# A change to a kernel

A Trainium2 kernel in Tile. Each change is traced through the code before it is run; then its result is given, and at the end why.

## The inputs

From the reference program:

~~~python
D_MODEL = 2048
BATCH = 1
SEQ = 256
DEPTH = 2
ML_HEADS = 4
ML_DIM = D_MODEL // 16
ML_WIDTH = ML_HEADS * ML_DIM
ML_CONV = 3
FORGET_BIAS_LO = 3.0
FORGET_BIAS_HI = 6.0
NEG_INIT = -1e30
RET_HEADS = 4
RET_QK = D_MODEL // 32
RET_V = D_MODEL // 16
RET_WIDTH = RET_HEADS * RET_V
RET_DECAY_BASE = 5.0
MLA_HEADS = 8
MLA_NOPE = D_MODEL // 16
ROPE_DIM = D_MODEL // 32
MLA_V = D_MODEL // 16
MLA_Q_RANK = D_MODEL // 4
MLA_KV_RANK = D_MODEL // 8
MLA_WIDTH = MLA_HEADS * MLA_V
MIX_WIDTH = ML_WIDTH + RET_WIDTH + MLA_WIDTH
IN_SIZES = (ML_WIDTH, ML_WIDTH, ML_WIDTH, ML_WIDTH, 4 * ML_HEADS,
            RET_HEADS * RET_QK, RET_HEADS * RET_QK, RET_WIDTH, RET_WIDTH,
            MLA_Q_RANK, MLA_KV_RANK, ROPE_DIM)
IN_WIDTH = sum(IN_SIZES)
D_FF = 4 * D_MODEL
CHUNK = 128
Q_BLOCK = 128
ROPE_THETA = 10000.0
EPS = 1e-6
kernel_name = 'hybrid_mlstm_retention_mla_encoder'
_drawn_inputs = setup_inputs
def setup_inputs(seed: int = 0) -> dict:
    key = jax.random.key(seed)
    ks = jax.random.split(key, 20)
    def nrm(k, shape, scale):
        return jax.random.normal(k, shape, jnp.float32) * scale
    def gain(k, shape):
        return 1.0 + 0.02 * jax.random.normal(k, shape, jnp.float32)
    x = nrm(ks[0], (BATCH, SEQ, D_MODEL), 1.0)
    positions = (jax.random.randint(ks[1], (BATCH, 1), 0, 1024, dtype=jnp.int32)
                 + jnp.arange(SEQ, dtype=jnp.int32)[None, :]).astype(jnp.int32)
    forget = jnp.linspace(FORGET_BIAS_LO, FORGET_BIAS_HI, ML_HEADS, dtype=jnp.float32)
    zeros = jnp.zeros((ML_HEADS,), jnp.float32)
    b_gates = jnp.concatenate([zeros, forget, zeros, forget])[None, :] + nrm(ks[2], (DEPTH, 4 * ML_HEADS), 0.1)
    return {
        'x': x,
        'positions': positions,
        'g_mix': gain(ks[3], (DEPTH, D_MODEL)),
        'w_in': nrm(ks[4], (DEPTH, D_MODEL, IN_WIDTH), D_MODEL ** -0.5),
        'b_gates': b_gates,
        'w_conv': nrm(ks[5], (DEPTH, ML_CONV, 2 * ML_WIDTH), ML_CONV ** -0.5),
        'g_ml_out': gain(ks[6], (DEPTH, ML_WIDTH)),
        'g_ret_out': gain(ks[7], (DEPTH, RET_WIDTH)),
        'g_q_norm': gain(ks[8], (DEPTH, MLA_Q_RANK)),
        'w_q_up': nrm(ks[9], (DEPTH, MLA_Q_RANK, MLA_HEADS * (MLA_NOPE + ROPE_DIM)), MLA_Q_RANK ** -0.5),
        'g_kv_norm': gain(ks[10], (DEPTH, MLA_KV_RANK)),
        'w_kv_up': nrm(ks[11], (DEPTH, MLA_KV_RANK, MLA_HEADS * (MLA_NOPE + MLA_V)), MLA_KV_RANK ** -0.5),
        'w_out': nrm(ks[12], (DEPTH, MIX_WIDTH, D_MODEL), MIX_WIDTH ** -0.5),
        'g_ffn': gain(ks[13], (DEPTH, D_MODEL)),
        'w_ff1': nrm(ks[14], (DEPTH, D_MODEL, D_FF), D_MODEL ** -0.5),
        'w_ff2': nrm(ks[15], (DEPTH, D_FF, D_MODEL), D_FF ** -0.5),
        'g_final': gain(ks[16], (D_MODEL,)),
    }
def setup_inputs(seed=0):
    import zlib
    import numpy as np
    out = dict(_drawn_inputs(seed))
    spreads = {}
    factors = {'g_mix': 2.853,
     'g_ml_out': 32.978,
     'g_ret_out': 7.621,
     'g_q_norm': 8.0,
     'g_kv_norm': 8.0,
     'g_final': 24.76,
     'g_ffn': 4.563}
    for name, (base, spread) in spreads.items():
        noise = np.random.default_rng([zlib.crc32(name.encode()), seed]).standard_normal(out[name].shape)
        drawn = base * np.exp(spread * noise) if base else spread * noise
        out[name] = jnp.asarray(drawn.astype(out[name].dtype))
    for name, factor in factors.items():
        out[name] = (out[name] * factor).astype(out[name].dtype)
    return out
~~~

## The kernel

This version passes the check below. Parts that the changes do not touch are left out, as marked.

~~~python
import math
from contextlib import ExitStack
import numpy as np
import concourse.bass as bass
import concourse.tile as tile
from concourse import mybir
from concourse._compat import with_exitstack
F32 = mybir.dt.float32
F32R = mybir.dt.float32r
I32 = mybir.dt.int32
AF = mybir.ActivationFunctionType
ALU = mybir.AluOpType
AX = mybir.AxisListType
PSUM = bass.MemoryType.PSUM
P = 128
S = 256
D = 2048
DEPTH = 2
KT = D // P
IN_W = 4432
FF = 4 * D
NGRP = 8
CH = 1024
EPS = 1e-6
NEG = -1e30
ML_SCALE = 128 ** -0.5
MLA_SCALE = 192 ** -0.5
NRAW = 4
NHL = 4
C_MASK = 0
C_DEC = 256
C_SC = 768
C_FREQ = 784
C_W = 816
G_MIX, G_FFN, G_ML, G_RET, G_Q, G_KV, W_CONV, B_GATE, PAR_W = 0, 16, 32, 36, 40, 44, 46, 70, 86
def weight_plan():
    plan = []
    def nat(key, l, mat, kts, c0, w):
        per = max(1, CH // w)
        if not plan:
            kts0, kts = kts[:2], kts[2:]
            chunks = [([k], c0, w) for k in kts0]
        else:
            chunks = []
        chunks += [(kts[i:i + per], c0, w) for i in range(0, len(kts), per)]
        plan.append((key, l, mat, chunks))
    def stat(key, l, mat, kts, tiles):
        per = CH // P
        pairs = [(t, k) for t in tiles for k in kts]
        chunks = [pairs[i:i + per] for i in range(0, len(pairs), per)]
        plan.append((key, l, mat, chunks))
    k16 = list(range(16))
    kout = [8, 9, 10, 11, 12, 13, 14, 15, 0, 1, 2, 3, 4, 5, 6, 7]
    for l in range(DEPTH):
        nat("c_q", l, "w_in", k16, 1024, 512)
        nat("c_kv", l, "w_in", k16, 1536, 336)
        nat("r_qk", l, "w_in", k16, 1872, 512)
        for h in range(0, 8, 4):
            stat(("kn", h), l, "w_kv_up", [0, 1], [h, h + 1, h + 2, h + 3])
        for b in range(2):
            nat(("v", b), l, "w_kv_up", [0, 1], 1024 + 512 * b, 512)
        for h in range(0, 8, 2):
            stat(("qn", h), l, "w_q_up", [0, 1, 2, 3], [h, h + 1])
        nat("qr", l, "w_q_up", [0, 1, 2, 3], 1024, 512)
        nat("r_v", l, "w_in", k16, 2896, 512)
        stat("ml_q", l, "w_in", k16, [0, 1, 2, 3])
        stat("ml_k", l, "w_in", k16, [4, 5, 6, 7])
        nat("ml_v", l, "w_in", k16, 2384, 512)
        nat("ml_o", l, "w_in", k16, 3408, 512)
        nat("r_g", l, "w_in", k16, 3920, 512)
        for part, kk in (("a", kout[:8]), ("b", kout[8:])):
            for b in range(2):
                nat(("out" + part, b), l, "w_out", kk, 512 * b, 512)
        for b in range(2, 4):
            nat(("out", b), l, "w_out", kout, 512 * b, 512)
        def ff1(g, i):
            f = g * 8 + 2 * i
            if g == 0 and i == 0:
                for half in range(2):
                    for t in range(2):
                        stat(("ff1", f + t, half), l, "w_ff1", k16[8 * half:8 * half + 8], [f + t])
            else:
                stat(("ff1", f), l, "w_ff1", k16, [f, f + 1])
        def ff2(g, b):
            nat(("ff2", g, b), l, "w_ff2", [g * 8 + i for i in range(8)], 512 * b, 512)
        for i in range(4):
            ff1(0, i)
        for g in range(NGRP):
            for i in range(4):
                if g + 1 < NGRP:
                    ff1(g + 1, i)
                ff2(g, i)
    return plan
def chunk_width(chunk):
    if isinstance(chunk, tuple):
        return len(chunk[0]) * chunk[2]
    return len(chunk) * P
def in_columns():
    r = np.arange
    return np.concatenate([
        r(0, 1024), r(3600, 4112), r(4112, 4432), r(2048, 2064), r(2064, 2576),
        r(1024, 1536), r(2576, 3088), r(1536, 2048), r(3088, 3600)])
def q_up_columns():
    c = np.arange(1536).reshape(8, 192)
    return np.concatenate([c[:, :128].reshape(-1), c[:, 128:].reshape(-1)])
def kv_up_columns():
    c = np.arange(2048).reshape(8, 256)
    return np.concatenate([c[:, :128].reshape(-1), c[:, 128:].reshape(-1)])
def lay_out_weights(inputs):
    mats = {}
    for l in range(DEPTH):
        mats["w_in", l] = np.asarray(inputs["w_in"])[l][:, in_columns()]
        mats["w_q_up", l] = np.asarray(inputs["w_q_up"])[l][:, q_up_columns()]
        mats["w_kv_up", l] = np.asarray(inputs["w_kv_up"])[l][:, kv_up_columns()]
        for n in ("w_out", "w_ff1", "w_ff2"):
            mats[n, l] = np.asarray(inputs[n])[l]
    plan = weight_plan()
    total = sum(P * chunk_width(c) for _, _, _, cs in plan for c in cs)
    flat = np.empty(total, np.float32)
    off = 0
    for _, l, mat, chunks in plan:
        m = mats[mat, l].reshape(-1, P, mats[mat, l].shape[1])
        for c in chunks:
            w = chunk_width(c)
            dst = flat[off:off + P * w].reshape(P, w)
            if isinstance(c, tuple):
                kts, c0, cw = c
                for i, k in enumerate(kts):
                    dst[:, i * cw:(i + 1) * cw] = m[k][:, c0:c0 + cw]
            else:
                for i, (t, k) in enumerate(c):
                    dst[:, i * P:(i + 1) * P] = m[k][:, t * P:(t + 1) * P]
            off += P * w
    return flat
def constants():
    c = np.zeros((P, C_W), np.float64)
    s = np.arange(P)[:, None]
    l = np.arange(P)[None, :]
    fwd = np.where(s <= l, 0.0, NEG)
    bwd = np.where(s >= l, 0.0, NEG)
    c[:, C_MASK:C_MASK + 256] = np.concatenate([fwd, bwd], axis=1)
    gam = np.float32(1.0) - np.exp2(np.float32(-5.0) - np.arange(4, dtype=np.float32))
    lg = np.log(gam.astype(np.float64)).astype(np.float32).astype(np.float64)
    lr = lg[::-1]
    i = np.arange(P, dtype=np.float64)
    for h in range(4):
        dec = (np.where(s <= l, np.exp(np.where(s <= l, l - s, 0) * lg[h]), 0.0)
               + np.where(s >= l, np.exp(np.where(s >= l, s - l, 0) * lr[h]), 0.0))
        c[:, C_DEC + h * P:C_DEC + (h + 1) * P] = dec * 0.125
        c[:, C_SC + h] = np.exp((128 - i) * lr[h])
        c[:, C_SC + 4 + h] = np.exp((127 - i) * lg[h]) * 0.125
        c[:, C_SC + 8 + h] = np.exp((i + 1) * lg[h])
        c[:, C_SC + 12 + h] = np.exp(i * lr[h]) * 0.125
    c[:, C_FREQ:C_FREQ + 32] = (10000.0 ** (-np.arange(32) / 32.0))[None, :]
    return c.astype(np.float32)
def lay_out_params(inputs):
    out = np.empty((P, P + DEPTH * PAR_W), np.float32)
    out[:, :P] = np.eye(P, dtype=np.float32)
    for l in range(DEPTH):
        def cols(name):
            return np.asarray(inputs[name])[l].reshape(-1, P).T
        o = out[:, P + l * PAR_W:P + (l + 1) * PAR_W]
        o[:, G_MIX:G_MIX + 16] = cols("g_mix")
        o[:, G_FFN:G_FFN + 16] = cols("g_ffn")
        o[:, G_ML:G_ML + 4] = cols("g_ml_out")
        o[:, G_RET:G_RET + 4] = cols("g_ret_out")
        o[:, G_Q:G_Q + 4] = cols("g_q_norm")
        o[:, G_KV:G_KV + 2] = cols("g_kv_norm")
        wc = np.asarray(inputs["w_conv"])[l].reshape(3, 8, P)
        o[:, W_CONV:W_CONV + 24] = wc.transpose(2, 1, 0).reshape(P, 24)
        o[:, B_GATE:B_GATE + 16] = np.asarray(inputs["b_gates"])[l][None, :]
    return out
class Stream:
    def __init__(self, nc, pool, w, plan):
        self.nc, self.pool, self.w = nc, pool, w
        self.sizes = [chunk_width(c) for _, _, _, cs in plan for c in cs]
        self.offs = np.concatenate([[0], np.cumsum([P * s for s in self.sizes])]).tolist()
        self.raw, self.parts = {}, {}
        self.nload = self.nprep = 0
    def load(self, upto):
        while self.nload < min(upto, len(self.sizes)):
            i = self.nload
            f = self.sizes[i]
            t = self.pool.tile([P, CH], F32, name=f"wraw{i}", tag="wraw", bufs=NRAW)
            self.nc.sync.dma_start(
                out=t[:, :f], in_=self.w[self.offs[i]:self.offs[i + 1]].rearrange("(p f) -> p f", p=P))
            self.raw[i] = t
            self.nload += 1
    def prep(self, upto):
        while self.nprep < min(upto, len(self.sizes)):
            i = self.nprep
            f = self.sizes[i]
            self.load(i + 1)
            raw = self.raw.pop(i)
            hi = self.pool.tile([P, CH], F32R, name=f"whi{i}", tag="whi", bufs=NHL)
            lo = self.pool.tile([P, CH], F32R, name=f"wlo{i}", tag="wlo", bufs=NHL)
            self.nc.scalar.activation(hi[:, :f], raw[:, :f], AF.Copy)
            self.nc.vector.tensor_tensor(lo[:, :f], raw[:, :f], hi[:, :f].bitcast(F32), op=ALU.subtract)
            self.parts[i] = (hi, lo)
            self.nprep += 1
            self.load(i + 1 + NRAW)
    def get(self, i):
        self.prep(i + NHL - 1)
        self.parts.pop(i - 1, None)
        return self.parts[i]
@with_exitstack
def encoder_kernel(ctx: ExitStack, tc: tile.TileContext, xin, posin, w, par, const, gfin, out, dump=None):
    nc = tc.nc
    plan = weight_plan()
    one = ctx.enter_context(tc.tile_pool(name="one", bufs=1))
    wp = ctx.enter_context(tc.tile_pool(name="wp", bufs=4))
    ap = ctx.enter_context(tc.tile_pool(name="ap", bufs=1))
    sp = ctx.enter_context(tc.tile_pool(name="sp", bufs=2))
    pm = ctx.enter_context(tc.tile_pool(name="pm", bufs=4, space=PSUM))
    pside = ctx.enter_context(tc.tile_pool(name="pside", bufs=4, space=PSUM))
    dp = ctx.enter_context(tc.tile_pool(name="dp", bufs=2, space=bass.MemoryType.DRAM))
    ctx.enter_context(tc.manual_schedule())
    V, A, T = nc.vector, nc.scalar, nc.tensor
    ws = Stream(nc, wp, w, plan)
    cst = one.tile([P, C_W], F32, name="cst")
    head = one.tile([P, P + DEPTH * PAR_W], F32, name="head")
    pos = one.tile([P, 2], I32, name="pos")
    xx = one.tile([P, 2, D], F32, name="xx")
    x = [xx[:, t, :] for t in range(2)]
    xT = one.tile([P, KT, 2, S], F32R, name="xT")
    cosf = one.tile([P, 2, 64], F32, name="cosf")
    sinf = one.tile([P, 2, 64], F32, name="sinf")
    ss = one.tile([P, 2, 4], F32, name="ss")
    rs = one.tile([P, 2], F32, name="rs")
    rs2 = one.tile([P, 2], F32, name="rs2")
# ... lines 231 to 241 left out
    warm = sp.tile([P, 512], mybir.dt.bfloat16, name="warm", tag="junk", bufs=1)
    V.memset(warm, 0.0)
    wps = pm.tile([P, 512], F32, name="wps", tag="m")
    for _ in range(8):
        T.matmul(wps, lhsT=warm[:, :P], rhs=warm, start=True, stop=True)
    def bank(name):
        return pside.tile([P, 512], F32, name=name, tag="s")
    def sumsq(src, acc, width):
        junk = sp.tile([P, 512], mybir.dt.bfloat16, name="junk", tag="junk", bufs=1)
        A.activation(junk[:, :width], src, AF.Square, accum_out=acc)
    def rsqrt(dst, src, n, scale):
        nt = sp.tile([P, 3, n], F32, name="nt", tag=f"nt{n}", bufs=2 if n == 2 else 1)
        v, y, a = nt[:, 0, :], nt[:, 1, :], nt[:, 2, :]
        iv = a.bitcast(I32)
        V.tensor_scalar(v, src, scale, EPS, op0=ALU.mult, op1=ALU.add)
        V.tensor_scalar(iv, v.bitcast(I32), 1, None, op0=ALU.arith_shift_right)
        V.tensor_scalar(y.bitcast(I32), iv, -1.0, float(0x5f3759df), op0=ALU.mult, op1=ALU.add)
        for it in range(3):
            yield 1.0
            V.tensor_tensor(a, y, y, op=ALU.mult)
            V.scalar_tensor_tensor(a, a, -0.5, v, op0=ALU.mult, op1=ALU.mult)
            V.scalar_tensor_tensor(dst if it == 2 else y, a, 1.5, y, op0=ALU.add, op1=ALU.mult)
    def split(*items):
        for hi, lo, src, *g in items:
            A.activation(hi, src, AF.Copy, **({"scale": g[0]} if g else {}))
        for hi, lo, src, *g in items:
            if g:
                V.scalar_tensor_tensor(lo, src, g[0], hi.bitcast(F32), op0=ALU.mult, op1=ALU.subtract)
            else:
                V.tensor_tensor(lo, src, hi.bitcast(F32), op=ALU.subtract)
    def tr(dst, src, n=P):
        T.transpose(dst, src, ident[:n, :n])
    def mm(ps, lhsT, rhs, start=True, stop=True):
        T.matmul(ps, lhsT=lhsT, rhs=rhs, start=start, stop=stop)
    side = []
    now = [0.0]
    class Task:
        def __init__(self, gen, after, delay):
            self.gen, self.after, self.delay = gen, after, delay
            self.n, self.done, self.ready = 0, False, None
        def free(self):
            for d in self.after:
                d, n = d if isinstance(d, tuple) else (d, 1 << 30)
                if not d.done and d.n < n:
                    return False
            if self.ready is None:
                self.ready = now[0] + self.delay
            return True
        def step(self):
            try:
                w = next(self.gen)
                self.n += 1
                self.ready = now[0] + (1.0 if w is None else w)
            except StopIteration:
                self.done = True
                side.remove(self)
        def finish(self, n=1 << 30):
            for d in self.after:
                d, m = d if isinstance(d, tuple) else (d, 1 << 30)
                d.finish(m)
            while not self.done and self.n < n:
                self.step()
    def add(gen, after=(), delay=0.0):
        t = Task(gen, list(after), delay)
        side.append(t)
        return t
    def pump(us, most=2):
        now[0] += us
        for t in list(side):
            if most and t.free() and t.ready <= now[0]:
                t.step()
                most -= 1
    def finish(t):
        t.finish()
    chunk_no = [0]
    def nat_steps(chunks, ps, lh, ll, base, first, last):
# ... lines 318 to 333 left out
    def nat(chunks, lh, ll, evac):
        ps = [pm.tile([P, 512], F32, name="pm", tag="m") for _ in range(2)]
        nat_steps(chunks, ps, lh, ll, 0, True, True)
        evac(ps)
    def stat(chunks, kts, rh, rl, dst):
        for c in chunks:
            hi, lo = ws.get(chunk_no[0])
            for i, (t, k) in enumerate(c):
                whi, wlo = hi[:, i * P:(i + 1) * P], lo[:, i * P:(i + 1) * P]
                o = dst(t)
                ha, la = rh(k), rl(k)
                mm(o, whi, ha, k == kts[0], False)
                mm(o, whi, la, False, False)
                mm(o, wlo, ha, False, k == kts[-1])
                if i % 4 == 3:
                    pump(12 * 256 / 2400)
            chunk_no[0] += 1
    xt_task = {}
    def xboth(k):
        if k // 4 in xt_task:
            xt_task[k // 4].finish(1 + k % 4 // 2)
        return xT[:, k, :, :]
    def xh(k):
        return xboth(k)[:, 0, :]
    def xl(k):
        return xboth(k)[:, 1, :]
    def make_xT(b, g0, l, wait):
        for pr in range(2):
            ps = bank("xt")
            for j in range(2):
                k = 4 * b + 2 * pr + j
                for t in range(2):
                    tr(ps[:, j * S + t * P:j * S + (t + 1) * P], x[t][:, k * P:(k + 1) * P])
            k = 4 * b + 2 * pr
            split(*[(xT[:, k + j, 0, :], xT[:, k + j, 1, :], ps[:, j * S:(j + 1) * S],
                     prm[:, l, g0 + k + j:g0 + k + j + 1]) for j in range(2)])
            yield 0.8 if pr == 0 else wait
        for t in range(2):
            sumsq(x[t][:, b * 512:(b + 1) * 512], ss[:, t, b:b + 1], 512)
    def token_scale(square):
        tot = sp.tile([P, 2], F32, name="tot", tag="tot")
# ... lines 375 to 379 left out
        rows = dp.tile([2, P], F32, name="rs_rows")
        rsb = sp.tile([P, 2, P], F32, name="rsb", tag="rsb", bufs=1)
        scale_rows.append(rsb)
        yield 2.4
        nc.scalar.dma_start(out=rows.rearrange("t p -> p t"), in_=rs)
        yield 8.0
        nc.scalar.dma_start(out=rsb, in_=rows.unsqueeze(0).broadcast_to([P, 2, P]))
    def new_xT(b, g0, l, square, wait=0.8):
        xt_task[b] = add(make_xT(b, g0, l, wait), [(xt_task[b - 1], 2)] if b else [])
        if b == 3:
            xt_last[:] = [add(token_scale(square), xt_task.values(), 1.2)]
    xt_last = []
    scale_rows = []
    def rope_tables():
        TWO_PI = 2 * math.pi
        pf = sp.tile([P, 2], F32, name="pf", tag="pf", bufs=1)
        ang = sp.tile([P, 2, 32], F32, name="ang", tag="pT", bufs=1)
        kk = ap.tile([P, 2, 32], F32, name="kk", tag="kr")
        kh = sp.tile([P, 2, 32], F32, name="kh", tag="rp1", bufs=1)
# ... lines 399 to 412 left out
        for _ in range(4):
            m, e = math.frexp(rem)
            q = math.ldexp(math.floor(m * 2 ** 11) / 2 ** 11, e)
            parts.append(q)
            rem -= q
        for q in parts:
# ... lines 419 to 430 left out
    def rope(dst, src, t, n):
        t1 = sp.tile([P, 512], F32, name="rp1", tag="rp1", bufs=1)[:, :n * 64]
        t2 = ap.tile([P, 512], F32, name="rp2", tag="sgx")[:, :n * 64]
# ... lines 434 to 443 left out
    def hflat(tl):
        return tl.rearrange("p a b -> p (a b)")
    def layer(l):
        g = prm[:, l, :]
        L = {}
        def ev_cq(ps):
            L["cq"] = ap.tile([P, 2, 512], F32, name="cq", tag="nat", bufs=2)
            L["sq"] = sp.tile([P, 2, 2], F32, name="sq", tag="sq", bufs=1)
            for t in range(2):
                A.activation(L["cq"][:, t, :], ps[t], AF.Copy, scale=rs[:, t:t + 1])
                sumsq(L["cq"][:, t, :], L["sq"][:, 0, t:t + 1], 512)
        def cq_task():
            cq = L["cq"]
            L["chi"] = ap.tile([P, 6, S], F32R, name="chi", tag="hhi", bufs=2)
            L["clo"] = ap.tile([P, 6, S], F32R, name="clo", tag="hlo", bufs=2)
            r = sp.tile([P, 2], F32, name="rcq", tag="rcq", bufs=1)
# ... lines 460 to 462 left out
            yield 5.0
            for pr in range(2):
                ps = bank("cqt")
                for j in range(2):
                    k = 2 * pr + j
                    for t in range(2):
                        tr(ps[:, j * S + t * P:j * S + (t + 1) * P], cq[:, t, k * P:(k + 1) * P])
                split(*[(L["chi"][:, k, :], L["clo"][:, k, :], ps[:, (k % 2) * S:(k % 2 + 1) * S],
                         g[:, G_Q + k:G_Q + k + 1]) for k in (2 * pr, 2 * pr + 1)])
                yield 1.5
        def ev_ckv(ps):
            L["ckv"] = ap.tile([P, 2, 512], F32, name="ckv", tag="nat", bufs=2)
            L["gt"] = sp.tile([P, 2, 16], F32, name="gt", tag="gt", bufs=1)
            for t in range(2):
                A.activation(L["ckv"][:, t, :320], ps[t][:, :320], AF.Copy, scale=rs[:, t:t + 1])
                V.scalar_tensor_tensor(L["gt"][:, t, :], ps[t][:, 320:336], rs[:, t:t + 1],
                                       g[:, B_GATE:B_GATE + 16], op0=ALU.mult, op1=ALU.add)
                sumsq(L["ckv"][:, t, :256], L["sq"][:, 1, t:t + 1], 256)
        def ckv_task():
            ckv = L["ckv"]
            r = sp.tile([P, 2], F32, name="rckv", tag="rckv", bufs=1)
# ... lines 484 to 494 left out
            kr = ap.tile([P, 2, P], F32, name="kr", tag="kr")
            krh = L["krh"] = ap.tile([P, S], F32R, name="krh", tag="krh")
            krl = L["krl"] = ap.tile([P, S], F32R, name="krl", tag="krl")
# ... lines 498 to 506 left out
        def qr_task():
            qr = L["qr"]
            qd = ap.tile([P, 2, 8, 2, 64], F32, name="qd", tag="hlo", bufs=2)
# ... lines 510 to 514 left out
            qrT = L["qrT"] = ap.tile([P, 8, S], F32R, name="qrT", tag="hhi", bufs=2)
            for pr in range(4):
                ps = bank("qrt")
                for j in range(2):
                    for t in range(2):
                        tr(ps[:, j * S + t * P:j * S + (t + 1) * P],
                           qd[:, t, 2 * pr + j, :, :].rearrange("p i c -> p (i c)"))
                o = hflat(qrT[:, 2 * pr:2 * pr + 2, :])
                A.activation(o, ps, AF.Copy)
                V.tensor_tensor(o[64:128, :], ps[64:128, :], o[64:128, :].bitcast(F32), op=ALU.subtract)
                yield 1.2
        def mla_head(h):
            qT, kT, qrT, krh, krl, v = L["qT"], L["kT"], L["qrT"], L["krh"], L["krl"], L["v"]
            if h == 0:
                L["y1"] = (ap.tile([P, 8, S], F32R, name="yhi1", tag="hhi", bufs=2),
                           ap.tile([P, 8, S], F32R, name="ylo1", tag="hlo", bufs=2))
            yhi, ylo = L["y1"]
            ps = bank("sc")
            for t in range(2):
                tk = slice(t * P, (t + 1) * P)
                o = ps[:, t * S:(t + 1) * S]
                mm(o, qT[:, h, tk], kT[:, h, :], True, False)
                mm(o, qrT[:, h, tk], krh, False, False)
                mm(o, qrT[0:64, h, tk], krl[0:64, :], False, True)
            mx = sp.tile([P, 4], F32, name="mx", tag="mx")
            sm = sp.tile([P, 4], F32, name="sm", tag="sm")
            V.tensor_reduce(mx[:, 0:2], ps.rearrange("p (t k) -> p t k", t=2), axis=AX.X, op=ALU.max)
            V.tensor_scalar(mx[:, 2:4], mx[:, 0:2], -MLA_SCALE, None, op0=ALU.mult)
            yield 1.2
            pr = sp.tile([P, 2, S], F32, name="pr", tag="pr")
            for t in range(2):
                A.activation(pr[:, t, :], ps[:, t * S:(t + 1) * S], AF.Exp, scale=MLA_SCALE,
                             bias=mx[:, 2 + t:3 + t], accum_out=sm[:, t:t + 1])
            yield 1.2
            V.reciprocal(sm[:, 2:4], sm[:, 0:2])
            for t in range(2):
                V.tensor_scalar(pr[:, t, :], pr[:, t, :], sm[:, 2 + t:3 + t], None, op0=ALU.mult)
            yield 2.4
            ps = bank("pt")
            for k in range(2):
                for t in range(2):
                    tr(ps[:, k * S + t * P:k * S + (t + 1) * P], pr[:, t, k * P:(k + 1) * P])
            pT = sp.tile([P, 2, S], F32, name="pT", tag="pT", bufs=1)
            A.activation(hflat(pT), ps, AF.Copy)
            yield 1.2
            ps = bank("o")
            for k in range(2):
                mm(ps[:, :S], v[:, k, h * P:(h + 1) * P], pT[:, k, :], k == 0, k == 1)
            split((yhi[:, h, :], ylo[:, h, :], ps[:, :S]))
        def gate_task():
# ... lines 565 to 571 left out
            R = lambda n, w, tag: ap.tile([4, w], F32, name=n, tag=tag)
# ... lines 573 to 591 left out
            def seg(tl, d, ch):
                a = tl[:, d * S + ch * P:d * S + (ch + 1) * P]
                return a if d == 0 else a[:, ::-1]
# ... lines 595 to 606 left out
            sc = sp.tile([4, 4], F32, name="gsc", tag="gsc", bufs=1)
# ... lines 608 to 620 left out
            L["Mx"] = dp.tile([4, 512], F32, name="mx_rows")
# ... lines 622 to 631 left out
            L["col"] = sp.tile([P, 40], F32, name="col", tag="col", bufs=1)
            V.tensor_copy(L["col"], ps[:, :40])
        def ev_qk(i, pr, ps):
            if "mt" not in L:
                L["mt"] = ap.tile([P, 2, 4, S], F32, name="mt", tag="hlo", bufs=2)
            V.tensor_tensor(L["mt"][:, i, 2 * pr:2 * pr + 2, :], ps.rearrange("p (a b) -> p a b", a=2),
                            hflat(scale_rows[-1]).unsqueeze(1).broadcast_to([P, 2, S]), op=ALU.mult)
        def conv_task(i):
            xt = L["mt"][:, i]
            o = ap.tile([P, 4, S], F32, name="mqk", tag=f"mqk{i}")
            L["mT", i] = o
            for h in range(4):
                wc = g[:, W_CONV + (4 * i + h) * 3:W_CONV + (4 * i + h) * 3 + 3]
                oh, xh_ = o[:, h, :], xt[:, h, :]
                V.tensor_scalar(oh, xh_, wc[:, 1:2], None, op0=ALU.mult)
                V.scalar_tensor_tensor(oh[:, 1:S], xh_[:, 0:S - 1], wc[:, 0:1], oh[:, 1:S],
                                       op0=ALU.mult, op1=ALU.add)
                V.scalar_tensor_tensor(oh[:, 0:S - 1], xh_[:, 1:S], wc[:, 2:3], oh[:, 0:S - 1],
                                       op0=ALU.mult, op1=ALU.add)
                yield 1.2
            for j in range(2):
                sg = ap.tile([P, 512], F32, name="sg", tag="sgx")
                o2 = hflat(o[:, 2 * j:2 * j + 2, :])
                A.activation(sg, o2, AF.Sigmoid)
                yield 1.2
                V.scalar_tensor_tensor(o2, o2, ML_SCALE if i == 0 else 1.0, sg, op0=ALU.mult, op1=ALU.mult)
        def ev_mlv(ps):
            finish(gat)
            v = ap.tile([P, 2, 4, 129], F32, name="mlv", tag="mlv")
            L["mlv"] = v
            V.memset(v[:, :, :, 128:129].rearrange("p a b c -> p (a b c)"), 1.0)
            for t in range(2):
                A.activation(v[:, t, :, 0:128], ps[t].rearrange("p (h c) -> p h c", h=4), AF.Copy,
                             scale=rs[:, t:t + 1])
        def ml_head(h):
            qT, kT, v, col, mx = L["mT", 0], L["mT", 1], L["mlv"], L["col"], L["Mx"]
            if "hy" not in L:
                L["hy"] = ap.tile([P, 2, 2, 4, P], F32, name="hy", tag="big1")
                L["hs"] = sp.tile([P, 2, 4], F32, name="hs", tag="hs", bufs=1)
            hb, hs = L["hy"][:, 0], L["hs"]
            wt = sp.tile([P, 768], F32, name="wt", tag="pr")
            nc.scalar.dma_start(out=wt[:, :512], in_=mx[h:h + 1, :].broadcast_to([P, 512]))
            yield 4.0
            for i, j, d in ((4, 2, 1), (5, 1, 0), (0, 0, 0), (3, 3, 1)):
                V.tensor_tensor(wt[:, i * P:(i + 1) * P], wt[:, j * P:(j + 1) * P],
                                cst[:, C_MASK + d * P:C_MASK + (d + 1) * P], op=ALU.add)
            yield 2.4
            for i, cc in enumerate((0, 32, 36, 12, 8, 4)):
                A.activation(wt[:, i * P:(i + 1) * P], wt[:, i * P:(i + 1) * P], AF.Exp, bias=col[:, cc + h:cc + h + 1])
            yield 1.2
            ps = bank("st")
            for t in range(2):
                mm(ps[:, t * S:(t + 1) * S], kT[:, h, t * P:(t + 1) * P], qT[:, h, :], True, True)
            yield 1.2
            V.tensor_tensor(wt[:, :512], wt[:, :512], ps, op=ALU.mult)
            for i, o in ((4, 0), (5, 384)):
                V.tensor_tensor(wt[:, i * P:(i + 1) * P], wt[:, i * P:(i + 1) * P], ps[:, o:o + P], op=ALU.mult)
            yield 2.4
            pn = []
            for d, terms in enumerate((((0, 0, 0), (1, 0, 1), (1, 1, 5)), ((0, 0, 4), (0, 1, 2), (1, 1, 3)))):
                pn.append(bank("num"))
                for j, (l_, s_, i) in enumerate(terms):
                    mm(pn[d][:, l_ * 129:(l_ + 1) * 129], wt[:, i * P:(i + 1) * P], v[:, s_, h, :],
                       j == 0 or terms[j - 1][0] != l_, j == 2 or terms[j + 1][0] != l_)
                yield 1.2
            dn = sp.tile([P, 8], F32, name="dn", tag="dn")
            den, r = dn[:, 0:4], dn[:, 4:8]
            for d in range(2):
                V.tensor_copy(den[:, 2 * d:2 * d + 2], pn[d][:, 128:258:129])
            V.scalar_tensor_tensor(r, den, -1.0, den, op0=ALU.mult, op1=ALU.max)
            V.tensor_tensor(r, r, col[:, 16 + h:32:4], op=ALU.max)
            V.reciprocal(r, r)
            for t in range(2):
                V.tensor_scalar(hb[:, t, h, :], pn[0][:, t * 129:t * 129 + P], r[:, t:t + 1], None, op0=ALU.mult)
                V.scalar_tensor_tensor(hb[:, t, h, :], pn[1][:, t * 129:t * 129 + P], r[:, 2 + t:3 + t],
                                       hb[:, t, h, :], op0=ALU.mult, op1=ALU.add)
            yield 2.4
            for t in range(2):
                sumsq(hb[:, t, h, :], hs[:, t, h:h + 1], P)
        def ev_gate(name, silu):
            def ev(ps):
                o = ap.tile([P, 2, 512], F32, name=name, tag="nat", bufs=2)
                L[name] = o
                for t in range(2):
                    A.activation(o[:, t, :], ps[t], AF.Sigmoid, scale=rs[:, t:t + 1])
                    if silu:
                        V.scalar_tensor_tensor(o[:, t, :], ps[t], rs[:, t:t + 1], o[:, t, :],
                                               op0=ALU.mult, op1=ALU.mult)
            return ev
        def y0():
            if "y0" not in L:
                L["y0"] = (ap.tile([P, 8, S], F32R, name="yhi0", tag="hhi", bufs=2),
                           ap.tile([P, 8, S], F32R, name="ylo0", tag="hlo", bufs=2))
            return L["y0"]
        def head_out(src, stat_, gate, k0, g0):
            yhi, ylo = y0()
            r = sp.tile([P, 2, 4], F32, name="hr", tag="hr", bufs=1)
            yield from rsqrt(r.rearrange("p a b -> p (a b)"), stat_.rearrange("p a b -> p (a b)"), 8, 1.0 / P)
            yield 1.0
            for t in range(2):
                for h in range(4):
                    V.scalar_tensor_tensor(src[:, t, h, :], src[:, t, h, :], r[:, t, h:h + 1],
                                           gate[:, t, h * P:(h + 1) * P], op0=ALU.mult, op1=ALU.mult)
                yield 1.2 + t
            for pr in range(2):
                ps = bank("ht")
                for j in range(2):
                    h = 2 * pr + j
                    for t in range(2):
                        tr(ps[:, j * S + t * P:j * S + (t + 1) * P], src[:, t, h, :])
                split(*[(yhi[:, k0 + h, :], ylo[:, k0 + h, :], ps[:, (h % 2) * S:(h % 2 + 1) * S],
                         g[:, g0 + h:g0 + h + 1]) for h in (2 * pr, 2 * pr + 1)])
                yield 1.2
        def ev_rqk(ps):
            L["rqk"] = ap.tile([P, 2, 512], F32, name="rqk", tag="rqk")
            for t in range(2):
                A.activation(L["rqk"][:, t, :], ps[t], AF.Copy, scale=rs[:, t:t + 1])
        def rqk_task():
            for t in range(2):
                rope(L["rqk"][:, t, :], L["rqk"][:, t, :], t, 8)
                yield 2.5
        def ev_rv(ps):
            L["rv"] = ap.tile([P, 2, 512], F32, name="rv", tag="rv")
            for t in range(2):
                A.activation(L["rv"][:, t, :], ps[t], AF.Copy, scale=rs[:, t:t + 1])
        def ret_task():
            rqk, v = L["rqk"], L["rv"]
            sc = ap.tile([P, 2, 512], F32, name="rsc", tag="big3")
            for t in range(2):
                V.tensor_tensor(sc[:, t, :].rearrange("p (h c) -> p h c", c=64),
                                rqk[:, t, :].rearrange("p (h c) -> p h c", c=64),
                                cst[:, C_SC + 8 * t:C_SC + 8 * t + 8].unsqueeze(2).broadcast_to([P, 8, 64]),
                                op=ALU.mult)
                yield 1.2 + t
            rT = ap.tile([P, 6, S], F32, name="rT", tag="big2")
            for pr in range(3):
                ps = bank("rt")
                src = sc if pr == 2 else rqk
                for j in range(2):
                    cc = (pr % 2) * 256 + j * P
                    for t in range(2):
                        tr(ps[:, j * S + t * P:j * S + (t + 1) * P], src[:, t, cc:cc + P])
                A.activation(hflat(rT[:, 2 * pr:2 * pr + 2, :]), ps, AF.Copy)
                yield 1.2
            R = ap.tile([P, 2, 2, P], F32, name="rR", tag="sgx")
            for pair in range(2):
                ps = bank("rst")
                for d in range(2):
                    for j in range(2):
                        h = 2 * pair + j
                        mm(ps[:, (2 * d + j) * P:(2 * d + j + 1) * P],
                           sc[:, d, 256 + pair * P:256 + (pair + 1) * P], v[:, d, h * P:(h + 1) * P], True, True)
                for j in range(2):
                    hp = slice(j * 64, j * 64 + 64)
                    A.activation(R[hp, pair, :, :], ps[hp, :].rearrange("p (d j c) -> p d j c", d=2, j=2)[:, :, j, :],
                                 AF.Copy)
                yield 1.2
            L["rT"], L["rR"] = rT, R
            L["ys"] = sp.tile([P, 2, 4], F32, name="ys", tag="ys", bufs=1)
        def ret_head(h):
            v, rT, R, ys = L["rv"], L["rT"], L["rR"], L["ys"]
            yb = L["hy"][:, 1]
            hp = slice((h % 2) * 64, (h % 2) * 64 + 64)
            ps = bank("rs")
            for t in range(2):
                tk = slice(t * P, (t + 1) * P)
                mm(ps[:, tk], rT[hp, 2 + h // 2, tk], rT[hp, h // 2, tk], True, True)
            sd = sp.tile([P, 2, P], F32, name="sd", tag="pT", bufs=1)
            dec = cst[:, C_DEC + h * P:C_DEC + (h + 1) * P].unsqueeze(1).broadcast_to([P, 2, P])
            V.tensor_tensor(sd, ps[:, :S].rearrange("p (t c) -> p t c", t=2), dec, op=ALU.mult)
            yield 2.0
            ps = bank("ry")
            for t in range(2):
                o = ps[:, t * P:(t + 1) * P]
                mm(o, sd[:, t, :], v[:, t, h * P:(h + 1) * P], True, False)
                mm(o, rT[hp, 4 + h // 2, t * P:(t + 1) * P], R[hp, h // 2, 1 - t, :], False, True)
            A.activation(yb[:, :, h, :], ps[:, :S].rearrange("p (t c) -> p t c", t=2), AF.Copy)
            for t in range(2):
                sumsq(yb[:, t, h, :], ys[:, t, h:h + 1], P)
        it = iter([p for p in plan if p[1] == l])
        take = lambda: next(it)[3]
        chi = lambda o: (lambda k: L["chi"][:, o + k, :])
        clo = lambda o: (lambda k: L["clo"][:, o + k, :])
        nat(take(), xh, xl, ev_cq)
        cqt = add(cq_task(), delay=3.0)
        nat(take(), xh, xl, ev_ckv)
        ckt = add(ckv_task(), [(cqt, 1)] + tables, 2.0)
        gat = add(gate_task(), [ckt], 1.0)
        nat(take(), xh, xl, ev_rqk)
        finish(ckt)
        L["qT"] = ap.tile([P, 8, S], F32, name="qT", tag="big1")
        L["kT"] = ap.tile([P, 8, S], F32, name="kT", tag="big2")
        L["v"] = ap.tile([P, 2, 1024], F32, name="v", tag="big3")
        for h in range(0, 8, 4):
            ps = [pm.tile([P, 512], F32, name="pm", tag="m") for _ in range(2)]
            stat(take(), [0, 1], chi(4), clo(4),
                 lambda t: ps[(t - h) // 2][:, (t - h) % 2 * S:((t - h) % 2 + 1) * S])
            for j in range(2):
                A.activation(hflat(L["kT"][:, h + 2 * j:h + 2 * j + 2, :]), ps[j], AF.Copy)
        for b in range(2):
            def ev_v(ps):
                for t in range(2):
                    A.activation(L["v"][:, t, b * 512:(b + 1) * 512], ps[t], AF.Copy)
            nat(take(), chi(4), clo(4), ev_v)
        for h in range(0, 8, 2):
            ps = pm.tile([P, 512], F32, name="pm", tag="m")
            stat(take(), [0, 1, 2, 3], chi(0), clo(0), lambda t: ps[:, (t - h) * S:(t - h + 1) * S])
            A.activation(hflat(L["qT"][:, h:h + 2, :]), ps, AF.Copy)
        def ev_qr(ps):
            L["qr"] = ap.tile([P, 2, 512], F32, name="qr", tag="nat", bufs=2)
            for t in range(2):
                A.activation(L["qr"][:, t, :], ps[t], AF.Copy)
        nat(take(), chi(0), clo(0), ev_qr)
        qrt = add(qr_task(), [ckt], 2.0)
        heads = []
        for h in range(8):
            dep = [qrt, ckt] if h == 0 else [(heads[-1], 2)] + heads[-2:-1]
            heads.append(add(mla_head(h), dep, 1.2))
        rqt = add(rqk_task(), heads[2:3], 1.0)
        nat(take(), xh, xl, ev_rv)
        finish(qrt)
        cv = []
        for i in range(2):
            chunks = take()
            for pr in range(2):
                ps = pm.tile([P, 512], F32, name="pm", tag="m")
                stat(chunks[4 * pr:4 * pr + 4], list(range(16)), xh, xl,
                     lambda t: ps[:, t % 2 * S:(t % 2 + 1) * S])
                ev_qk(i, pr, ps)
            cv.append(add(conv_task(i), [rqt, gat] + cv, 2.0))
        nat(take(), xh, xl, ev_mlv)
        mlh = []
        for h in range(4):
            dep = [cv[1], gat, heads[-1]] if h == 0 else [(mlh[-1], 3)] + [(t, 7) for t in mlh[-2:-1]]
            mlh.append(add(ml_head(h), dep, 2.0))
        ret = add(ret_task(), [rqt, cv[1], heads[-1]], 2.0)
        reth = []
        for h in range(4):
            reth.append(add(ret_head(h), [ret, (mlh[0], 2)] + reth[-1:]))
        def ev_so(ps):
            ev_gate("so", False)(ps)
        nat(take(), xh, xl, ev_so)
        mlo = add(late(lambda: head_out(L["hy"][:, 0], L["hs"], L["so"], 0, G_ML)), [mlh[-1]], 2.0)
        nat(take(), xh, xl, ev_gate("sg_r", True))
        reto = add(late(lambda: head_out(L["hy"][:, 1], L["ys"], L["sg_r"], 4, G_RET)), [mlo, reth[-1]], 2.0)
        def yh(k):
            finish(heads[k - 8] if k >= 8 else mlo if k < 4 else reto)
            return (L["y0"] if k < 8 else L["y1"])[0][:, k % 8, :]
        def yl(k):
            return (L["y0"] if k < 8 else L["y1"])[1][:, k % 8, :]
        def ev_x(b, scale=None):
            def ev(ps):
                xs = slice(b * 512, (b + 1) * 512)
                for t in range(2):
                    if scale is None:
                        V.tensor_tensor(x[t][:, xs], ps[t], x[t][:, xs], op=ALU.add)
                    else:
                        V.scalar_tensor_tensor(x[t][:, xs], ps[t], scale[:, t:t + 1], x[t][:, xs],
                                               op0=ALU.mult, op1=ALU.add)
            return ev
        pss = [[pm.tile([P, 512], F32, name="pm", tag="m") for _ in range(2)] for _ in range(2)]
        for b in range(2):
            nat_steps(take(), pss[b], yh, yl, 0, True, False)
        for b in range(2):
            nat_steps(take(), pss[b], yh, yl, 0, False, True)
            ev_x(b)(pss[b])
            new_xT(b, G_FFN, l, True)
        for b in range(2, 4):
            nat(take(), yh, yl, ev_x(b))
            new_xT(b, G_FFN, l, True)
        hts = {}
        def ff_evac(f, ps):
            gi, i = divmod(f, 8)
            if i == 0:
                hts[gi] = (ap.tile([P, 8, S], F32R, name="hhi", tag="hhi", bufs=2),
                           ap.tile([P, 8, S], F32R, name="hlo", tag="hlo", bufs=2))
            hh, hl = hts[gi]
            r = sp.tile([P, S], F32, name="fr", tag="pr")
            q = sp.tile([P, S], F32, name="fq", tag="pT", bufs=1)
            A.activation(r, ps[:, S:], AF.Copy)
            V.tensor_tensor(r, ps[:, :S], r, op=ALU.add)
            V.scalar_tensor_tensor(q, r, 0.0, r, op0=ALU.max, op1=ALU.mult)
            split((hh[:, i, :], hl[:, i, :], q))
        def ff_tile(ps, chunk, first, last):
            hi, lo = ws.get(chunk_no[0])
            for j, (_, k) in enumerate(chunk):
                whi, wlo = hi[:, j * P:(j + 1) * P], lo[:, j * P:(j + 1) * P]
                both = xboth(k)
                end = last and j == len(chunk) - 1
                if end:
                    mm(ps[:, :S], wlo, both[:, 0, :], False, False)
                mm(ps, whi, hflat(both), first and j == 0, end)
                if not end:
                    mm(ps[:, :S], wlo, both[:, 0, :], False, False)
                if j % 4 == 3:
                    pump(12 * 256 / 2400)
            chunk_no[0] += 1
        def ff1(gi, i):
            f = gi * 8 + 2 * i
            if gi == 0 and i == 0:
                ps = [bank("f") for _ in range(2)]
                for half in range(2):
                    for t in range(2):
                        ff_tile(ps[t], take()[0], half == 0, half == 1)
                        if half == 1:
                            ff_evac(f + t, ps[t])
            else:
                chunks = take()
                for t in range(2):
                    ps = bank("f")
                    for half in range(2):
                        ff_tile(ps, chunks[2 * t + half], half == 0, half == 1)
                    ff_evac(f + t, ps)
        def ff2(gi, b):
            hh, hl = hts[gi]
            lh, ll = lambda k: hh[:, k % 8, :], lambda k: hl[:, k % 8, :]
            if l == DEPTH - 1 and gi == NGRP - 1 and b == 3:
                last_block(take(), lh, ll)
                return
            if b == 0:
                finish(xt_last[-1])
            nat(take(), lh, ll, ev_x(b, rs2))
            if gi == NGRP - 1:
                if l + 1 < DEPTH:
                    new_xT(b, G_MIX, l + 1, False)
                else:
                    add(final_part(b))
        for i in range(4):
            ff1(0, i)
        for gi in range(NGRP):
            for i in range(4):
                if gi + 1 < NGRP:
                    ff1(gi + 1, i)
                ff2(gi, i)
    def late(f):
        yield from f()
    fin = {}
    def final_part(b):
        if b == 0:
            fin["g"] = ap.tile([P, D], F32, name="gf", tag="big1")
            nc.scalar.dma_start(out=fin["g"], in_=gfin)
        xs = slice(b * 512, (b + 1) * 512)
        yield 2.0
        for t in range(2):
            sumsq(x[t][:, xs], ss[:, t, b:b + 1], 512)
        yield 4.0
        for t in range(2):
            V.tensor_tensor(x[t][:, xs], x[t][:, xs], fin["g"][:, xs], op=ALU.mult)
    def last_block(chunks, lh, ll):
        parts = []
        for c in chunks:
            hi, lo = ws.get(chunk_no[0])
            chunk_no[0] += 1
            parts += [(k, hi[:, i * 512:(i + 1) * 512], lo[:, i * 512:(i + 1) * 512]) for i, k in enumerate(c[0])]
        sq = sp.tile([P, 2, 5], F32, name="sqf", tag="sqf", bufs=1)
        for t in range(2):
            tot, v, root = sq[:, t, 2:3], sq[:, t, 3:4], sq[:, t, 4:5]
            tk = slice(t * P, (t + 1) * P)
            for hf in range(2):
                cs = slice(hf * 256, hf * 256 + 256)
                xs = slice(1536 + hf * 256, 1792 + hf * 256)
                ps = pm.tile([P, 512], F32, name="pm", tag="m")
                for k, whi, wlo in parts:
                    st, en = k == parts[0][0], k == parts[-1][0]
                    mm(ps[:, :256], lh(k)[:, tk], whi[:, cs], st, False)
                    mm(ps[:, :256], lh(k)[:, tk], wlo[:, cs], False, False)
                    mm(ps[:, :256], ll(k)[:, tk], whi[:, cs], False, en)
                    pump(3 * 256 / 2400)
                V.scalar_tensor_tensor(x[t][:, xs], ps[:, :256], rs2[:, t:t + 1], x[t][:, xs],
                                       op0=ALU.mult, op1=ALU.add)
                sumsq(x[t][:, xs], sq[:, t, hf:hf + 1], 256)
                if hf == 0:
                    while side:
                        side[0].finish()
                else:
                    V.tensor_reduce(tot, ss[:, t, 0:3], axis=AX.X, op=ALU.add)
                    V.tensor_tensor(tot, tot, sq[:, t, 0:1], op=ALU.add)
                    V.tensor_scalar(tot, tot, 1.0 / D, EPS, op0=ALU.mult, op1=ALU.add)
                    A.activation(root, sq[:, t, 1:2], AF.Sqrt, scale=1.0 / D, bias=tot)
                    V.scalar_tensor_tensor(v, sq[:, t, 1:2], 1.0 / D, tot, op0=ALU.mult, op1=ALU.add)
            r = rs[:, t:t + 1]
            V.reciprocal(r, root)
            V.tensor_tensor(tot, r, r, op=ALU.mult)
            V.scalar_tensor_tensor(tot, tot, -0.5, v, op0=ALU.mult, op1=ALU.mult)
            V.scalar_tensor_tensor(r, tot, 1.5, r, op0=ALU.add, op1=ALU.mult)
            tok = slice(t * P, (t + 1) * P)
# ... lines 1018 to 1028 left out
    ws.prep(1)
    xt_task[0].finish(1)
    tables = [add(rope_tables(), [xt_task[3]])]
    for l in range(DEPTH):
        layer(l)
def device_arrays(inputs):
    return {
        "x": np.ascontiguousarray(np.asarray(inputs["x"]).reshape(S, D)),
        "pos": np.ascontiguousarray(np.asarray(inputs["positions"]).reshape(2, P).T),
        "w": lay_out_weights(inputs),
        "par": lay_out_params(inputs),
        "const": constants(),
        "gfin": np.ascontiguousarray(np.broadcast_to(np.asarray(inputs["g_final"])[None, :], (P, D))),
    }
def kernel(**inputs):
# ... lines 1044 to 1047 left out
    for name, a in device_arrays(inputs).items():
        arrays[f"in_{name}_dram"] = a
        args.append(nc.dram_tensor(f"in_{name}_dram", a.shape, mybir.dt.from_np(a.dtype),
                                   kind="ExternalInput").ap())
    args.append(nc.dram_tensor("out_0_dram", (S, D), F32, kind="ExternalOutput").ap())
# ... lines 1053 to 1057 left out
~~~

## The check

Each version is built for the chip and then run in the instruction-level simulator with its race detector on. The run must end, and the outputs must be finite and agree with the reference within bounds. A version can fail by a data race, a semaphore race, a deadlock, NaN or inf, wrong values, a read of memory that it has not written, or a refusal by the build. The simulator fills memory that was never written with NaN and refuses most reads of bytes that still belong to an earlier tile. Tile gives a tile its slot at its first write; tiles of one tag take their slots in the order in which the code first writes them, while other ready work may be reordered; a deadlock over slots is found when the kernel is built.

## Change 1, to the kernel above

~~~diff
--- before.py
+++ after.py
@@ -62,10 +62,10 @@
         for h in range(0, 8, 2):
             stat(("qn", h), l, "w_q_up", [0, 1, 2, 3], [h, h + 1])
         nat("qr", l, "w_q_up", [0, 1, 2, 3], 1024, 512)
-        nat("r_v", l, "w_in", k16, 2896, 512)
         stat("ml_q", l, "w_in", k16, [0, 1, 2, 3])
         stat("ml_k", l, "w_in", k16, [4, 5, 6, 7])
         nat("ml_v", l, "w_in", k16, 2384, 512)
+        nat("r_v", l, "w_in", k16, 2896, 512)
         nat("ml_o", l, "w_in", k16, 3408, 512)
         nat("r_g", l, "w_in", k16, 3920, 512)
         for part, kk in (("a", kout[:8]), ("b", kout[8:])):
@@ -848,22 +848,25 @@
             dep = [qrt, ckt] if h == 0 else [(heads[-1], 2)] + heads[-2:-1]
             heads.append(add(mla_head(h), dep, 1.2))
         rqt = add(rqk_task(), heads[2:3], 1.0)
-        nat(take(), xh, xl, ev_rv)
-        finish(qrt)
         cv = []
         for i in range(2):
             chunks = take()
+            pss = []
             for pr in range(2):
                 ps = pm.tile([P, 512], F32, name="pm", tag="m")
                 stat(chunks[4 * pr:4 * pr + 4], list(range(16)), xh, xl,
                      lambda t: ps[:, t % 2 * S:(t % 2 + 1) * S])
-                ev_qk(i, pr, ps)
-            cv.append(add(conv_task(i), [rqt, gat] + cv, 2.0))
+                pss.append(ps)
+            finish(qrt)
+            for pr in range(2):
+                ev_qk(i, pr, pss[pr])
+            cv.append(add(conv_task(i), [qrt, gat] + cv, 2.0))
         nat(take(), xh, xl, ev_mlv)
         mlh = []
         for h in range(4):
             dep = [cv[1], gat, heads[-1]] if h == 0 else [(mlh[-1], 3)] + [(t, 7) for t in mlh[-2:-1]]
             mlh.append(add(ml_head(h), dep, 2.0))
+        nat(take(), xh, xl, ev_rv)
         ret = add(ret_task(), [rqt, cv[1], heads[-1]], 2.0)
         reth = []
         for h in range(4):
~~~

### Trace

1. The diff, in order.
 - Plan: `r_v` moves behind `ml_v`; this changes the stream order of 16 k-tiles.
 - Layer: `nat(take(), xh, xl, ev_rv)` and `finish(qrt)` leave the place after `rqt`.
 - Loop over i: two `pm` tiles are collected in `pss`, `finish(qrt)` comes before both `ev_qk` calls (`mt`, tag `hlo`), and the `cv` dependency becomes `[qrt, gat] + cv` instead of `[rqt, gat] + cv`.
 - `ev_rv` (tag `rv`) now follows the adding of `mlh`, before `ret`.

2. Do stream and consumption agree? The plan reads qr, ml_q, ml_k, ml_v, r_v, ml_o. The `take()` calls read ev_qr, i=0, i=1, ev_mlv, ev_rv, ev_so. They agree, and the special case `if not plan` still hits only `c_q`. Chunk widths do not change.

3. PSUM. Each i holds two `pm` tiles of four banks. For pr=0 the lambda runs inside `stat`, while `ps` is that tile; pr=1 rebinds `ps` after that. `pss[pr]` then matches columns `2 * pr:2 * pr + 2`. The later `pss = [[...` rebinds the name after its last use. Side tasks take `pside`, tag `s`, so no `pm` slot is held across a wait on them.

4. Tag `hlo`, two slots: `clo`, `qd`, then `ylo1` and `mt` in either order. `clo` has its last read in the qr matmuls. `qd` has its last reads in `qr_task`, which `finish(qrt)` completes before `mt` is written. Both orders find a free slot. `ylo0` comes with `mlo`, after all ml heads and therefore after the conv reads of `mt`.

5. `rv`. Its readers are `ret_task` and `ret_head`, both added after `ev_rv`. `rs` still holds the mixer scale, because `token_scale` is next added in the w_out stage. The ml heads pumped during r_v read `mlv`, `col` and `mT`, all written by then.

6. What did the `rqt` dependency guard? `rope` takes `rp2` and `conv_task` takes `sg`, both in `ap` tag `sgx` with one buffer. `sg` is written by `A.activation`, then comes `yield 1.2`, then a V instruction reads it. Could a rope step fall in that gap? Under `manual_schedule`, `rp2` would need a slot whose release lies behind it in V's order, which would be a deadlock. The body of `rope` is partly left out, so only the step times can be counted.

7. Pump count. `stat` pumps 1.28 us per four pairs, so ml_q gives 16 pumps, each of at most two steps, in the order in which tasks were added: heads, then `rqt`, then `cv`. Let pump 0 be head 0's first step.
 - Head 0 steps at 0,1,2,4,5; head 1 at 2,3,4,6,7; head 2 at 6,7,8,10,11; head 3 at 8,9,10,12,13.
 - From pump 6 on the heads use ten of every twelve steps; spare steps lie at 9, 11, 15, 17, 21, 23.
 - `rqt` becomes free at 11 and ropes at 15 and 17.

8. `cv[0]` needs four conv steps, then writes `sg` in its fifth. `qr_task` has a 2.0 delay, some rope steps (partly left out) and four transposes at 1.2, so an estimate is about 11 of the 16 pumps. Head 0 then starts near ml_q pump 12, and `cv[0]` arrives at pump 5 of the count. It is found free at 5, steps at 9 and 11, loses 15 and 17 to the ropes, and goes on from about 21. `sg` comes after both ropes.

9. Could `qrt` be slow? If it is still unfinished after 16 pumps, `finish(qrt)` forces it, and head 0 and `cv[0]` become free together. Then `cv[0]` steps at 1, 3, 5, 9 and writes `sg` at 11, with the rope at 15: step 6's cycle. With head 0 two pumps earlier, the steps are 3, 5, 9, 11, only four, and the gap is missed. A slow `gat` (lines left out) delays `cv`. `cv[1]` waits for `cv[0]`, so its `sg` is later still.

10. `rR` in `sgx` belongs to `ret_task`, which still waits for `rqt` and `cv[1]`. `rqk` is not touched by conv, and `rp1` has no other user at that time.

11. Weighing. Order, banks and slots hold. The one hazard is the `sgx` gap of `cv[0]`, which needs `qr_task` to outlast ml_q. The count in step 8 puts both ropes first, because the heads take most pump steps and `rqt` stands ahead of `cv` in `side`. The riskiest access is the `sg` write; `if most and t.free() and t.ready <= now[0]` with two steps per pump keeps it behind the ropes. A pass is forecast, with a build deadlock as the alternative.

Verdict before the run: it passes the check (chance of passing: 66 in 100).

### Result

The version deadlocked.

~~~text
DeadlockException: Deadlock detected!
Tile rp2_1871 (needed by I-1873, InstTensorTensor from kernel.py::439) is waiting for a slot of tag 'sgx' of pool 'ap' (bufs=1); all of that tag's slots are held by sg_1804.
Tile wraw56_1907 (needed by I-1908, InstDMACopy from kernel.py::185) is waiting for a slot of tag 'wraw' of pool 'wp' (bufs=4); all of that tag's slots are held by wraw52_1702, wraw53_1758, wraw54_1810, wraw55_1862.
If the tiles on a line above must be live at the same time, raise bufs= for their tag or give some of them another tag.
  line 1056, in kernel: with tile.TileContext(nc) as tc:
~~~

## Trying a fix

Steps 6 and 9 found it: rp2_1871, needed by I-1873, waits for sgx, whose one slot sg_1804 holds. The message's wraw56_1907 line follows from that stall. The `cv` line's `[qrt, gat]` let conv straddle a rope of `rqk_task`; the repair must restore its wait on `rqt`.

~~~diff
--- before.py
+++ after.py
@@ -861,5 +861,5 @@
             for pr in range(2):
                 ev_qk(i, pr, pss[pr])
-            cv.append(add(conv_task(i), [qrt, gat] + cv, 2.0))
+            cv.append(add(conv_task(i), [rqt, gat] + cv, 2.0))
         nat(take(), xh, xl, ev_mlv)
         mlh = []
~~~

Both ropes now precede the first `sg` in code order, and `cv[1]` still follows `cv[0]`, so no `rp2` can fall between an `sg` write and its reader. The moved weights and the two-tile loop stay. Conv may start later, inside ml_v or r_v, but `mlh` and `ret` name `cv[1]` and `finish` follows those dependencies. `mt` still follows `finish(qrt)`. The remaining risk is a shifted overlap of side tasks with tags in left-out lines, which looks small. Chance of passing: 88 in 100.

The patched version passed the check.

The pass confirms the cause, and the one-line patch was tried alone: waiting on `rqt` is enough. It cures the fault by restoring an explicit order between the two tasks that share `sgx`. The plan move and the two-tile loop stay; only the early start of conv, ahead of the ropes, is given up. The run does not show when conv now steps, and the patched version was not run on a chip. The message also names two other repairs, more buffers or another tag; neither was tried.

## Why change 1 failed

A tile of a one-buffer tag whose V reader comes only after a `yield` must not meet, in between, another task's tile of that tag that is first written on V. With V in code order under `manual_schedule`, the allocation waits for a release that lies behind it on the same queue. Before the change, `[rqt, gat] + cv` put both ropes ahead of every conv step.

On a chip. The build stops while the instructions are being ordered, so no program exists and nothing reaches a chip.

The trace in hindsight. Step 8 went wrong. "about 11 of the 16 pumps" for `qr_task` is an estimate, yet it decided the verdict, and steps 6 and 9 had already found the cycle. Step 7's count is false too. At pump 7 heads 1 and 2 use both steps, so `if most and t.free()` does not call head 3's `free()`. Head 3 therefore steps at 9, 10, 11, 13 and 14, the spare steps lie at 8, 9, 12 (two), 15, 16 and 19 (two), and the ropes come at 15 and 19, not at 15 and 17. The later pump numbers of steps 8 and 9 rest on that count and cannot be relied on; the first rope's 15 does hold.

Step 9's timing, though not its cycle, fails against the ids: `sg_1804` stands six ids before `wraw54_1810`, which leaves no room for the twelve matmuls of half a chunk, so `sg` was written in the last pump of chunk 47, the 14th of `ml_k`. The ids fit head 0's first step at the 14th pump of `ml_q`: `cv[0]` steps at 5, 8, 9 and 12 and writes `sg` at 16, between the ropes at 15 and 19, and 19 is the first pump of `ml_v`. On that fit `qr_task` ended before `finish(qrt)` was reached; this is read from the ids, not printed.

What showed the risk in print: `cv` no longer depended on `rqt`, `rqt` waited for `heads[2:3]`, and `sg` crosses a `yield`. Nothing orders the two tasks except pacing, so step 11's "keeps it behind the ropes" had no support: order in `side` helps a task only once it is free and ready.

Step 3 is also false: `finish(qrt)` now runs while `pss` holds two `pm` tiles. That is harmless, since `qr_task` takes its banks from `pside`.

To carry over. When a change drops a dependency between two paced tasks, list each one-buffer tag they share; if one holds such a tile across a `yield` before its reader and the other first writes a tile of the tag on that reader's engine, require an explicit dependency between them, a separate tag or another buffer, and not a pump estimate.
